# A change to a kernel

A Trainium2 kernel in raw Bass. Each change is traced through the code before it is run; then its result is given, and at the end why.

## The inputs

From the reference program:

~~~python
D_MODEL = 2048
BATCH = 1
SEQ = 256
DEPTH = 1
HEAD_DIM = 128
N_MEM = 256
GRID_W = 64
DIL_PAIRS = ((128, 1), (512, 4), (2048, 16))
A_HEADS_PER_GROUP = 2
A_HEADS = A_HEADS_PER_GROUP * len(DIL_PAIRS)
A_BLOCK = 64
B_Q_HEADS = 6
B_KV_HEADS = 2
B_QBLOCK = 128
ROPE_THETA = 10000.0
C_HEADS = 4
N_BRANCH = 3
REL_BUCKETS = 32
REL_MAX_DIST = 1024
D_FF = -(-8 * D_MODEL // (3 * 256)) * 256
EPS = 1e-6
NEG = -1e30
A_W = A_HEADS * HEAD_DIM
A_OUT_W = A_HEADS_PER_GROUP * HEAD_DIM
B_QW = B_Q_HEADS * HEAD_DIM
B_KVW = B_KV_HEADS * HEAD_DIM
C_W = C_HEADS * HEAD_DIM
IN_SPLITS = (A_W, A_W, A_W, B_QW, B_KVW, B_KVW, C_W, N_BRANCH * D_MODEL)
IN_W = sum(IN_SPLITS)
CHUNK = 64
Q_BLOCK = 2 * CHUNK
MIX_WIDTH = D_MODEL
ATTN_WIDTH = MIX_WIDTH // 2
ATTN_HEADS = 8
ATTN_HEAD_DIM = ATTN_WIDTH // ATTN_HEADS
LRU_WIDTH = MIX_WIDTH - ATTN_WIDTH
LRU_BLOCKS = 8
LRU_BLOCK_DIM = LRU_WIDTH // LRU_BLOCKS
CONV_WIDTH = 4
LRU_C = 8.0
OFF_Q = 0
OFF_K = OFF_Q + ATTN_WIDTH
N_ADA = 6
def setup_inputs(seed=0):
    out = dict(first_inputs(seed))
    for name, value in second_inputs(seed + 1).items():
        if name != "x":
            out[name + "_2"] = value
    return out
def setup_inputs(seed=0):
    import zlib
    import numpy as np
    out = dict(_drawn_inputs(seed))
    spreads = {}
    factors = {'g_mix': 3.485,
     'g_qa': 5.034,
     'g_ka': 5.51,
     'g_qb': 6.414,
     'g_kb': 6.907,
     'g_mem': 5.092,
     'g_qc': 6.806,
     'g_kc': 7.192,
     'conv_b_2': 19.491,
     'lru_b_a_2': 64.0,
     'lru_b_x_2': 64.0,
     'g_attn_out_2': 105.819,
     'g_lru_out_2': 111.903,
     'g_ffn': 5.381,
     'b_ada_2': 4.89,
     'g_mix_2': 3.933,
     'g_ffn_2': 17.398}
    for name, (base, spread) in spreads.items():
        noise = np.random.default_rng([zlib.crc32(name.encode()), seed]).standard_normal(out[name].shape)
        drawn = base * np.exp(spread * noise) if base else spread * noise
        out[name] = __import__('jax').numpy.asarray(drawn.astype(out[name].dtype))
    for name, factor in factors.items():
        out[name] = (out[name] * factor).astype(out[name].dtype)
    return out
~~~

## The kernel

This version passes the check below. Parts that the changes do not touch are left out, as marked.

~~~python
import math
import numpy as np
import concourse.bass as bass
from concourse import mybir
F32 = mybir.dt.float32
F32R = mybir.dt.float32r
U32 = mybir.dt.uint32
ALU = mybir.AluOpType
ACT = mybir.ActivationFunctionType
AX = mybir.AxisListType
P = 128
D = 2048
SEQ = 256
TOK = SEQ // P
KT = D // P
# ... lines 16 to 18 left out
SCALE = 1.0 / math.sqrt(HD)
# ... lines 20 to 22 left out
D_FF = 5632
# ... lines 24 to 32 left out
TOPK = 16
BUCKETS, MAX_DIST = 32, 1024
# ... lines 35 to 65 left out
C_GMEM, C_GMIX, C_GFFN, C_GMIX2, C_GFFN2 = (16 * i for i in range(5))
# ... lines 67 to 73 left out
C_GATT = C_GLRU + 8
C_BF = C_GATT + 8
NCOLS = C_BF + 1
FOLD_MEM, FOLD_X, FOLD_O, FOLD_M, FOLD_FFN, FOLD_MIX2, FOLD_ATT, FOLD_LRU, FOLD_PEER = 0, 4, 8, 11, 15, 19, 27, 29, 31
SIGNALS = {
# ... lines 79 to 91 stand in the diff
    "chunk_out": "ACT: chunks out of PSUM", "head_ms": "DVE: heads' mean squares", "head_root": "ACT: their roots",
    "head_n": "DVE: chunks normed", "head_tr": "PE: chunks turned", "head_T": "DVE: turned chunks out of PSUM",
    "att_s": "PE: heads' scores", "att_m": "DVE: maxima", "att_e": "ACT: exponentials (two a head)",
    "att_t": "PE: turned probabilities", "att_p": "DVE: these out of PSUM", "att_v": "PE: outputs",
    "att_o": "DVE: outputs out of PSUM", "cmb_d": "DVE: groups' maxima compared", "cmb_e": "ACT: their exponentials",
    "o_ready": "DVE: dilated groups joined", "gate_st": "DMA: gate chunks in DRAM",
    "gl_in0": "DMA: gate in ring slot 0", "gl_in1": "slot 1", "gl_in2": "slot 2", "gl_in3": "slot 3",
    "gated": "DVE: branch chunks gated", "merge": "DVE: chunks merged", "wo_out": "DVE: chunks of w_o added to x",
# ... lines 100 to 133 left out
def program(nc, t):
# ... lines 135 to 138 left out
    raw = at("raw", [P, 4, 2048], F32, 0)
    hi = at("hi", [P, 4, 2048], F32R, 32 * K)
    lo = at("lo", [P, 4, 2048], F32R, 64 * K)
    XO = 96 * K
    x = at("x", [P, TOK, D], F32, XO)
    hTh = at("hTh", [P, KT, SEQ], F32R, 112 * K)
    hTl = at("hTl", [P, KT, SEQ], F32R, 128 * K)
    A = 144 * K
    memraw = at("memraw", [P, TOK, D], F32, 112 * K)
    memTh = at("memTh", [P, KT, SEQ], F32R, A)
    memTl = at("memTl", [P, KT, SEQ], F32R, A + 16 * K)
# ... lines 150 to 157 left out
    fold = at("fold", [P, 2, 4, SEQ], F32, A + 45 * K)
# ... lines 159 to 162 left out
    tabs = at("tabs", [32, 6], F32, A + 38 * K)
    oneh = at("oneh", [32, 512], F32, A + 32 * K)
    dmask = at("dmask", [6, 512], F32, A + 34 * K)
    bvec = at("bvec", [6, 512], F32, A + 36 * K)
# ... lines 167 to 235 left out
    CO = A + 57 * K
    ident = at("ident", [P, P], F32, CO)
# ... lines 238 to 240 left out
    cols = at("cols", [P, NCOLS], F32, CO + 2 * K)
# ... lines 242 to 252 left out
    warm = small("warm", [P, 1])
# ... lines 254 to 271 left out
    ps = nc.alloc_psum_tensor("ps", [P, 8, 512], F32)
    def pair(b):
        return ps[:, b:b + 2, :]
    def quarters(b):
        return ps[:, b:b + 2, :].rearrange("p b (k t) -> p (b k) t", t=SEQ)
# ... lines 277 to 280 left out
    def fold_bank(f):
        if FOLD_ATT <= f < FOLD_LRU:
            return 6
        return 4 if FOLD_M <= f < FOLD_FFN else 4 + 2 * (f % 2)
# ... lines 285 to 291 left out
    def sem(name):
        if name not in sems:
            assert name in SIGNALS, name
            sems[name] = nc.alloc_semaphore(name)
        return sems[name]
    raw_in = [sem(f"raw_in{s}") for s in range(4)]
    hi_done, lo_done, piece_used = sem("hi_done"), sem("lo_done"), sem("piece_used")
    head_quads = [0, 2, 3, 4, 5, 6, 7]
    ADA_IN = [sem("ada_in0"), sem("ada_in1")]
    with nc.Block() as block:
# ... lines 302 to 325 stand in the diff
                load(t["w_merge"], n + Q_BRANCH, n)
            with sp.Fori(0, 3 * FF_GROUPS) as n:
                load(t["w_ffn"], n + Q_FFN, n)
            with sp.Fori(0, Q_PEER - Q_IN2) as n:
                load(t["w_second"], n + Q_IN2, n)
            with sp.Fori(0, 2 * PEER_GROUPS) as n:
                load(t["w_peer"], n + Q_PEER, n)
            def store(k, cut):
                sp.dma_start(t["out"].rearrange("(k p) d -> p k d", p=P)[:, k, cut], x[:, k, cut])\
                    .then_inc(sem("out_st"), 16)
            sp.wait_ge(sem("final"), 1)
            store(0, slice(1536, D))
            sp.wait_ge(sem("final"), 2)
            store(0, slice(0, 1536))
            sp.wait_ge(sem("final"), 3)
            store(1, slice(1536, D))
            sp.wait_ge(sem("final_act"), 1)
            store(1, slice(0, 1536))
            sp.wait_ge(sem("out_st"), 64)
        @block.gpsimd
        def _(pool):
            def rest_piece(q, s):
                pool.wait_ge(hi_done, 4 * q + (s + 1))
                if not isinstance(q, int) or q >= 1:
# ... lines 350 to 356 stand in the diff
            pool.dma_start(gb[:, 0, :], t["g_qb"].to_broadcast([P, HD])).then_inc(sem("const_in"), 16)
            pool.dma_start(gb[:, 1, :], t["g_kb"].to_broadcast([P, HD])).then_inc(sem("const_in"), 16)
            pool.wait_ge(sem("bvec"), 1)
            pool.dma_start(bias_d, bvec[:]).then_inc(sem("bias_st"), 16)
            pool.wait_ge(sem("bias_st"), 16)
# ... lines 362 to 377 left out
            pool.wait_ge(lo_done, 4 * (Q_BRANCH + 1))
# ... lines 379 to 413 left out
            def rest_halves(q, s):
# ... lines 415 to 417 left out
                for k in range(2):
                    half = slice(1024 * k, 1024 * k + 1024)
# ... lines 420 to 463 left out
            def add_picks(h, k):
                pool.wait_ge(sem(f"w_add{k}"), 16 * TOPK * h)
                for n in range(TOPK):
                    to = bass.IndirectOffsetOnAxis(ap=cell[:, k, h, n:n + 1], axis=0)
# ... lines 468 to 495 left out
            def load_weights(g):
                pool.wait_ge(sem("peer_product"), g)
                at0 = slice(512 * g, 512 * g + 512) if isinstance(g, int) else bass.ds(g * 512, 512)
                pool.dma_start(wc[:, 0], w_d[:, at0].rearrange("(k p) n -> p k n", p=P)).then_inc(sem("wc_in0"), 16)
# ... lines 500 to 505 left out
        @block.scalar
        def _(act):
            def round_piece(q, s):
                act.wait_ge(raw_in[s], 16 * q + 16)
                if not isinstance(q, int) or q >= 1:
                    act.wait_ge(piece_used, 4 * q + (s - 3))
# ... lines 512 to 518 stand in the diff
                        act.wait_ge(sem("sq_done"), n - 1)
                    nc.scalar.activation(gst[:, k], src[:, k, 512 * c:512 * c + 512], ACT.Square,
                                         accum_out=sq[:, k, c:c + 1]).then_inc(sem("sq_done"), 1)
            def norm(src, f0, dst_t, held):
                act.wait_ge(sem("ms_done"), 2)
                nc.scalar.activation(rstd[:, 0, :], ssum[:], ACT.Sqrt).then_inc(sem("root_done"), 1)
                act.wait_ge(sem("rstd_done"), 2)
                def scaled(c):
                    for k in range(TOK):
                        cut = slice(512 * c, 512 * c + 512)
                        nc.scalar.activation(src[:, k, cut], src[:, k, cut], ACT.Copy, scale=rstd[:, 1, k:k + 1])\
                            .then_inc(sem("xn_done"), 1)
                scaled(0)
# ... lines 532 to 540 stand in the diff
                nc.scalar.activation(rstd[:, 0, m:m + 1], ssum[:, m:m + 1], ACT.Sqrt).then_inc(sem("root_done"), 1)
                act.wait_ge(sem("rstd_done"), n + 1)
            def tile_scaled(m, c, dst, turned):
                if m == 1:
                    act.wait_ge(sem("fold_tr"), turned + c + 1)
                cut = slice(512 * c, 512 * c + 512)
                nc.scalar.activation(dst[:, cut], x[:, m, cut], ACT.Copy, scale=rstd[:, 1, m:m + 1])\
                    .then_inc(sem("xn_done"), 1)
            def tile_hi(f0, m, g):
                act.wait_ge(sem("fold_t"), f0 + 4 * m + g + 1)
                nc.scalar.copy(hTh[:, 4 * g:4 * g + 4, tile_cut(m)], tile_bank(g)).then_inc(sem("fold_hi"), 1)
# ... lines 552 to 579 stand in the diff
                    ins = nc.scalar.activation(dst(k), ps[:, b + k, :], ACT.Copy, scale=rmem[:, 1, k:k + 1])
                ins.then_inc(sem("chunk_out"), 1)
            def between_scales_and_folds():
                round_piece(1, 3)
                act.wait_ge(piece_used, 4)
                memory_out(lambda k: gst[:, k, :], 0)
                round_piece(2, 0)
                round_piece(2, 1)
# ... lines 588 to 602 left out
            for q in range(Q_GATES):
# ... lines 604 to 609 left out
                if q in head_quads:
                    n = head_quads.index(q)
                    if n == 1:
                        act.wait_ge(sem("fold_lo"), FOLD_O)
                    if n >= 2:
                        act.wait_ge(sem("head_tr"), n)
                    if n >= 1:
                        nc.scalar.copy(stage[:], pair(2 * (q % 2))).then_inc(sem("chunk_out"), 1)
                    act.wait_ge(sem("head_ms"), n + 1)
                    nc.scalar.activation(hss[:, 1, :], hss[:, 0, :], ACT.Sqrt).then_inc(sem("head_root"), 1)
# ... lines 620 to 622 left out
                else:
                    dst = vAB[:, :, 4 * (q - 8):4 * (q - 8) + 4, :]
# ... lines 625 to 651 left out
                    act.wait_ge(sem("fold_tr"), FOLD_M)
# ... lines 653 to 687 left out
            act.wait_ge(sem("ms_done"), 3)
            nc.scalar.activation(rstd[:, 0, :], ssum[:], ACT.Sqrt).then_inc(sem("root_done"), 1)
            ffn_fold_hi(3)
            def silu(g):
                first = isinstance(g, int) and g == 0
                act.wait_ge(piece_used, 4 * Q_FFN + 4 if first else 12 * g + 4 * Q_FFN)
# ... lines 694 to 708 left out
            def ffn_hi(b, to):
                act.wait_ge(sem("ffn_tr"), b + 1)
                nc.scalar.copy(to[:], quarters(4)).then_inc(sem("ffn_hi"), 1)
# ... lines 712 to 727 left out
            def tile_square(u, n, m, c):
                if n >= 1:
                    act.wait_ge(sem("sq_done"), 8 * u + n - 1)
                nc.scalar.activation(gst[:, n % 2], x[:, m, 512 * c:512 * c + 512], ACT.Square, accum_out=sq[:, m, c:c + 1])\
                    .then_inc(sem("sq_done"), 1)
            def mix_square(m, c):
# ... lines 734 to 740 stand in the diff
            for c in range(4):
                mix_square(0, c)
            tile_root(3, 0)
            for c in range(4):
                tile_scaled(0, c, xn2, FOLD_MIX2)
            mix_square(1, 0)
            tile_hi(FOLD_MIX2, 0, 0)
            round_piece(Q_IN2, 1)
# ... lines 749 to 777 left out
            def attention_root():
                act.wait_ge(sem("ms2"), 1)
                nc.scalar.activation(rstd[:, 0, :], ssum[:], ACT.Sqrt).then_inc(sem("ms2_root"), 1)
# ... lines 781 to 793 left out
            def decays(half):
                tiles = range(4 * half, 4 * half + 4)
# ... lines 796 to 808 left out
            for c in range(IN_CHUNKS):
# ... lines 810 to 850 left out
                        act.wait_ge(sem("fold_lo"), FOLD_LRU)
                    if c == 0:
                        act.wait_ge(sem("fold_lo"), FOLD_ATT)
                    nc.scalar.copy(stage[:], pair(2 * (c % 2))).then_inc(sem("in_out"), 1)
                else:
                    half = 0 if c == 2 else 512
# ... lines 857 to 876 left out
            act.wait_ge(sem("fold_t"), FOLD_LRU + 2)
# ... lines 878 to 903 left out
                    act.wait_ge(sem("fold_lo"), FOLD_PEER + 8)
# ... lines 905 to 970 left out
                act.wait_ge(sem("sq_done"), 8 * 5 + 5 + k)
                nc.scalar.activation(gst[:, k], x[:, k, 1536:D], ACT.Square, accum_out=sq[:, k, 3:4])\
                    .then_inc(sem("sq_done"), 1)
            def end_root(k):
                act.wait_ge(sem("ms_done"), 8 + k)
                nc.scalar.activation(rstd[:, 0, k:k + 1], ssum[:, k:k + 1], ACT.Sqrt).then_inc(sem("root_done"), 1)
# ... lines 977 to 984 left out
        def _(dve):
# ... lines 986 to 991 left out
            def rest_piece(q, s):
                dve.wait_ge(hi_done, 4 * q + (s + 1))
                if not isinstance(q, int) or q >= 1:
                    dve.wait_ge(piece_used, 4 * q + (s - 3))
                V.tensor_tensor(lo[:, s, :], raw[:, s, :], hi[:, s, :].bitcast(F32), ALU.subtract).then_inc(lo_done, 1)
# ... lines 997 to 999 left out
            def fold_lo(f, dst, at0):
                dve.wait_ge(sem("fold_hi"), f + 1)
                V.tensor_tensor(dst[0][:, at0:at0 + 4, :], fold[:, f % 2], dst[1][:, at0:at0 + 4, :].bitcast(F32),
                                ALU.subtract).then_inc(sem("fold_lo"), 1)
            def fold_ready(f, turned):
                if turned is not None:
                    dve.wait_ge(sem("fold_tr"), turned)
                if f >= 2:
                    dve.wait_ge(sem("fold_hi"), f - 1)
                    dve.wait_ge(sem("fold_lo"), f - 1)
            def mean_squares(u):
                dve.wait_ge(sem("sq_done"), 8 * u + 8)
                step(V.tensor_reduce(ssum[:], sq[:], AX.X, ALU.add))
                V.tensor_scalar(ssum[:], ssum[:], 1.0 / D, EPS, ALU.mult, ALU.add).then_inc(sem("ms_done"), 1)
            def one_over_root(u):
                dve.wait_ge(sem("root_done"), u + 1)
                to = rmem if u == 0 else rstd
                V.reciprocal(to[:, 1, :], to[:, 0, :]).then_inc(sem("rstd_done"), 1)
# ... lines 1018 to 1037 stand in the diff
                V.tensor_scalar(ssum[:, m:m + 1], ssum[:, m:m + 1], 1.0 / D, EPS, ALU.mult, ALU.add)\
                    .then_inc(sem("ms_done"), 1)
            def tile_rstd(u, m):
                n = 2 * (u - 3) + 3 + m
                dve.wait_ge(sem("root_done"), n + 1)
                V.reciprocal(rstd[:, 1, m:m + 1], rstd[:, 0, m:m + 1]).then_inc(sem("rstd_done"), 1)
            def tile_gain(f0, m, g, shift, turned):
                dve.wait_ge(sem("fold_tr"), turned + 4 * m + g + 1)
                for k in range(4):
                    kt = 4 * g + k
                    ins = V.tensor_scalar(tile_bank(g)[:, k], tile_bank(g)[:, k], gmod[:, kt:kt + 1],
                                          modT[:, shift, kt:kt + 1], ALU.mult, ALU.add)
                ins.then_inc(sem("fold_t"), 1)
            def tile_lo(f0, m, g):
                dve.wait_ge(sem("fold_hi"), f0 + 4 * m + g + 1)
                part = (slice(None), slice(4 * g, 4 * g + 4), tile_cut(m))
# ... lines 1054 to 1075 stand in the diff
            rest_piece(1, 1)
            dve.wait_ge(sem("const_in"), 16 * 10)
            dve.wait_ge(sem("bias_mm"), 1)
            V.tensor_tensor(bvec[:, ::-1], ps[0:6, 7, :], dmask[:], ALU.add).then_inc(sem("bvec"), 1)
            stats(1)
# ... lines 1081 to 1087 stand in the diff
                dve.wait_ge(sem("chunk_out"), q + 1)
                if q == 0:
                    dve.wait_ge(sem("fold_lo"), FOLD_O)
                h8 = (gst if q == 0 else stage)[:].rearrange("p k (h d) -> p (k h) d", d=HD)
                s8 = stage2[:].rearrange("p k (h d) -> p (k h) d", d=HD)
# ... lines 1093 to 1120 left out
            def head_out(q):
# ... lines 1122 to 1125 left out
                for k in range(4):
# ... lines 1127 to 1131 left out
                    if h < 16:
                        scale = 1.0 if 6 <= h < 12 else SCALE
# ... lines 1134 to 1165 left out
            def attention_part(slot):
                h, part = divmod(slot, 3)
                if part == 0:
                    dve.wait_ge(sem("att_s"), h + 1)
                    if h < A_HEADS:
                        dve.wait_ge(sem(f"hank_in{h % 2}"), 16 * (h // 2 + 1))
                        for m in range(TOK):
                            half = ps[:, 4, SEQ * m:SEQ * m + SEQ]
# ... lines 1174 to 1216 left out
                    V.tensor_copy(fold[:, f % 2], quarters(fold_bank(f))).then_inc(sem("fold_t"), 1)
# ... lines 1218 to 1238 left out
                V.tensor_scalar(fold[:, f % 2], quarters(fold_bank(f)), 0.5, None, ALU.mult).then_inc(sem("fold_t"), 1)
# ... lines 1240 to 1244 left out
            def ada_piece(a, j, u, first):
                dve.wait_ge(ADA_IN[j % 2], 64 * a + 16 * (j // 2 + 1))
                acc = adaacc[:, u]
                for k in range(2):
                    m = 2 * j + k
                    col = cs[:, m:m + 1]
# ... lines 1251 to 1269 left out
            def ffn_fold(g):
                f = FOLD_FFN + g
                fold_ready(f, f + 1)
                for k in range(4):
                    kt = 4 * g + k
                    ins = V.tensor_scalar(fold[:, f % 2, k], quarters(fold_bank(f))[:, k],
                                          cols[:, C_GFFN + kt:C_GFFN + kt + 1], None, ALU.mult)
                ins.then_inc(sem("fold_t"), 1)
# ... lines 1278 to 1440 left out
            def fold_attention(g):
                f = FOLD_ATT + g
                fold_ready(f, f + 1)
                for k in range(4):
                    col = cols[:, C_GATT + 4 * g + k:C_GATT + 4 * g + k + 1]
                    ins = V.tensor_scalar(fold[:, f % 2, k], quarters(fold_bank(f))[:, k], col, None, ALU.mult)
                ins.then_inc(sem("fold_t"), 1)
# ... lines 1448 to 1493 left out
                        dve.wait_ge(sem("fold_tr"), FOLD_ATT)
# ... lines 1495 to 1531 left out
            def gated_output(n):
                half = slice(4 * n, 4 * n + 4)
# ... lines 1534 to 1537 left out
            for n in range(12):
                q, s = divmod(4 * Q_OUT2 + n, 4)
                if n in OUT_DONE:
# ... lines 1541 to 1545 left out
                    cut = slice(512 * c, 512 * c + 512)
# ... lines 1547 to 1567 left out
                    ins.then_inc(sem("fold_t"), 1)
# ... lines 1569 to 1607 left out
                    dve.wait_ge(sem("fold_tr"), FOLD_PEER + 8 - 2)
# ... lines 1609 to 1642 left out
            for k in range(TOK):
                pairs = top[:, k].rearrange("p (h e) n -> p h e n", e=2)
                first = pairs[:, :, 0].rearrange("p h (n o) -> p h n o", o=1).to_broadcast([P, 8, TOPK, TOPK])
                step(V.tensor_copy(second_key, pairs[:, :, 1]))
                second = second_key.rearrange("p h (o n) -> p h o n", o=1).to_broadcast([P, 8, TOPK, TOPK])
# ... lines 1648 to 1756 left out
            def last_chunk(c, k0, k1):
                cut = slice(512 * c, 512 * c + 512)
# ... lines 1759 to 1762 left out
            def gained(c):
                dve.wait_ge(sem("sq_done"), 8 * 5 + 2 * c + 2)
                cut = slice(512 * c, 512 * c + 512)
                gain = gfin[c // 2][:, 512 * (c % 2):512 * (c % 2) + 512].rearrange("p (o n) -> p o n", o=1)\
                    .to_broadcast([P, TOK, 512])
                step(V.tensor_tensor(x[:, :, cut], x[:, :, cut], gain, ALU.mult))
            def end_mean(k):
                dve.wait_ge(sem("sq_done"), 8 * 5 + 7 + k)
                step(V.tensor_reduce(ssum[:, k:k + 1], sq[:, k], AX.X, ALU.add))
                V.tensor_scalar(ssum[:, k:k + 1], ssum[:, k:k + 1], 1.0 / D, EPS, ALU.mult, ALU.add)\
                    .then_inc(sem("ms_done"), 1)
# ... lines 1774 to 1783 left out
            def others(c):
                cut = slice(512 * c, 512 * c + 512)
# ... lines 1786 to 1806 left out
            final_chunk(1)
        @block.tensor
        def _(pe):
            T = nc.tensor
            def split_products(out, th, tl, stat, s, cut, start, stop):
# ... lines 1812 to 1823 stand in the diff
                                             slice(512 * k, 512 * k + 512), s == 0 and k == 0, s == 3 and k == 3)
                ins.then_inc(piece_used, 1)
            def down_piece(q, s, b, th, tl, half=None):
                pe.wait_ge(lo_done, 4 * q + (s + 1))
                for m in range(TOK):
                    for k in range(4):
                        ins = split_products(ps[:, b + m, :], th, tl, (slice(None), k, slice(P * m, P * m + P)), s,
                                             slice(512 * k, 512 * k + 512), k == 0, k == 3)
                    if m == 0 and half is not None:
                        ins.then_inc(half, 1)
                ins.then_inc(piece_used, 1)
            def turn(b, tiles):
                for k in range(4):
                    for m in range(TOK):
                        ins = T.transpose(quarters(b)[:, k, P * m:P * m + P], tiles(k, m), ident[:])
                return ins
# ... lines 1840 to 1846 stand in the diff
                    T.matmul(ps[:, 2, 0:P], ones[:], ones[:], start=True, stop=True)
            def norm_turn(f0, g, src, u):
                if u == 0:
                    pe.wait_ge(sem(f"mem_in{g}"), 16)
                else:
                    pe.wait_ge(sem("xn_done"), 2 * g + 2)
                fold_turn(f0 + g, lambda k, m: src[:, m, P * (4 * g + k):P * (4 * g + k) + P])
            def tile_turn(f0, m, g, src, u):
                pe.wait_ge(sem("xn_done"), 8 * (u - 2) + 4 * m + g + 1)
                if m == 1:
                    pe.wait_ge(sem("fold_lo"), f0 + g + 1)
                for k in range(4):
                    ins = T.transpose(tile_bank(g)[:, k], src[:, P * (4 * g + k):P * (4 * g + k) + P], ident[:])
                ins.then_inc(sem("fold_tr"), 1)
            def tile_products(b, m, th, tl, at0, wh, wl, start, stop, mid=None):
                for k in range(4):
# ... lines 1863 to 1865 left out
                    cut = slice(512 * k, 512 * k + 512)
# ... lines 1867 to 1870 left out
            def normed_quad(f0, u, q, src, first):
                turned = lambda g: lambda: tile_turn(f0, 1, g, src, u)
                mid = {2: turned(0), 3: turned(2)}
                end = {2: turned(1), 3: turned(3)}
                for m in range(TOK):
                    for s in range(4):
                        if m == 0:
                            pe.wait_ge(lo_done, 4 * q + (s + 1))
                        pe.wait_ge(sem("fold_lo"), f0 + 4 * m + s + 1)
                        wh, wl = first if s == 0 else (hi[:, s], lo[:, s])
                        ins = tile_products(m, m, hTh, hTl, 4 * s, wh, wl, s == 0, s == 3, mid.get(s) if m == 0 else None)
                        if m == 1:
                            ins.then_inc(piece_used, 1)
                        elif s in end:
                            end[s]()
# ... lines 1886 to 1916 stand in the diff
                if n >= 1:
                    pe.wait_ge(sem("head_T"), n)
                else:
                    pe.wait_ge(sem("fold_t"), FOLD_O)
                src = gst if n == 0 else stage
# ... lines 1922 to 1962 left out
                        pe.wait_ge(sem("fold_lo"), FOLD_O)
# ... lines 1964 to 1988 left out
            for n in range(12):
# ... lines 1990 to 1992 left out
                    pe.wait_ge(sem("fold_lo"), FOLD_O + part + 1)
                if n == 2:
                    pe.wait_ge(sem("fold_t"), FOLD_M)
# ... lines 1996 to 2000 left out
                for k in range(4):
                    kt = 4 * part + k
# ... lines 2003 to 2011 left out
            def ada_sum(a, b, u):
# ... lines 2013 to 2015 left out
                for k in range(2):
                    half = slice(512 * k, 512 * k + 512)
# ... lines 2018 to 2033 left out
                    pe.wait_ge(sem("fold_lo"), FOLD_M + s + 1)
# ... lines 2035 to 2038 left out
                    pe.wait_ge(sem("fold_t"), FOLD_FFN + 1)
# ... lines 2040 to 2055 left out
                pe.wait_ge(sem("fold_lo"), FOLD_FFN + s + 1)
# ... lines 2057 to 2063 left out
            pe.wait_ge(sem("fold_t"), FOLD_MIX2)
# ... lines 2065 to 2118 left out
                    pe.wait_ge(sem("fold_lo"), FOLD_ATT)
# ... lines 2120 to 2183 left out
                    pe.wait_ge(sem("fold_t"), FOLD_ATT + 1)
                turn(fold_bank(FOLD_ATT + g), lambda k, m: att2[:, m, 4 * g + k]).then_inc(sem("fold_tr"), 1)
# ... lines 2186 to 2218 left out
            for n, (c, g) in enumerate(OUT_PIECES[:12]):
# ... lines 2220 to 2223 left out
                    pe.wait_ge(sem("fold_t"), FOLD_LRU)
                if c == 0:
                    pe.wait_ge(sem("fold_lo"), FOLD_ATT + g + 1)
                pe.wait_ge(lo_done, 4 * q + s + 1)
                th, tl = (attTh, attTl) if g < 2 else (hTh, hTl)
# ... lines 2229 to 2244 left out
            for m in range(TOK):
                for s in range(4):
                    if m == 0:
                        pe.wait_ge(lo_done, 4 * (Q_PQ - 1) + s + 1)
                    th, tl = (attTh, attTl) if s < 2 else (hTh, hTl)
# ... lines 2250 to 2261 left out
                    pe.wait_ge(sem("fold_lo"), FOLD_PEER + 8)
# ... lines 2263 to 2359 left out
def _tables():
    eye = np.eye(P, dtype=np.float32)
    d = np.arange(-255, 257, dtype=np.int64)
    half = BUCKETS // 2
# ... lines 2364 to 2368 left out
    oneh = (bucket[None, :] == np.arange(BUCKETS)[:, None]).astype(np.float32)
# ... lines 2370 to 2381 left out
    return {"ident": eye, "anti": eye[::-1], "iota": np.tile(np.arange(P, dtype=np.float32), (P, 1)),
# ... lines 2383 to 2391 left out
def kernel(**inputs):
# ... lines 2393 to 2400 left out
    first = np.concatenate([_wide(w_mem)] + [_wide(a) for a in (
# ... lines 2402 to 2405 left out
    gate, up = _wide(v["w_ffn_in"][0][:, :D_FF]), _wide(v["w_ffn_in"][0][:, D_FF:])
# ... lines 2407 to 2415 left out
    second = np.concatenate([q2[0], k2[0], v2[0], q2[1], k2[1], v2[1], lx[0], lx[1], ly[0], ly[1],
                             np.stack([out2[c, g] for c, g in OUT_PIECES]), _wide(v["peer_w_q_2"][0])])
# ... lines 2418 to 2423 left out
    cols = np.zeros((P, NCOLS), np.float32)
    for at0, name in ((C_GMEM, "g_mem"), (C_GMIX, "g_mix"), (C_GFFN, "g_ffn"), (C_GMIX2, "g_mix_2"), (C_GFFN2, "g_ffn_2")):
        cols[:, at0:at0 + 16] = _columns(v[name][0])
    for at0, n, name in ((0, 6, "g_qa"), (6, 6, "g_ka"), (12, 4, "g_qc"), (16, 4, "g_kc")):
# ... lines 2428 to 2430 left out
    for at0, name in ((C_CONVB, "conv_b_2"), (C_BA, "lru_b_a_2"), (C_BX, "lru_b_x_2"), (C_LAM, "lru_lambda_2"),
                      (C_GLRU, "g_lru_out_2"), (C_GATT, "g_attn_out_2")):
# ... lines 2433 to 2451 left out
~~~

## The check

Each version is built for the chip and then run in the instruction-level simulator with its race detector on. The run must end, and the outputs must be finite and agree with the reference within bounds. A version can fail by a data race, a semaphore race, a deadlock, NaN or inf, wrong values, a read of memory that it has not written, or a refusal by the build. The simulator fills memory that was never written with NaN and refuses most reads of bytes that still belong to an earlier tile.

## Change 1, to the kernel above

~~~diff
--- before.py
+++ after.py
@@ -79,13 +79,15 @@
     "raw_in0": "DMA: piece in slot 0 is loaded (16 each)", "raw_in1": "slot 1", "raw_in2": "slot 2", "raw_in3": "slot 3",
     "hi_done": "ACT: pieces rounded", "lo_done": "DVE or Pool: pieces whose rest is there",
     "piece_used": "PE: pieces whose products are done",
-    "ident_in": "DMA: identity", "mem_in0": "DMA: memory, columns 0-511", "mem_in1": "DMA: memory, columns 512-1023",
+    "ident_in": "DMA: identity", "mem_in0": "DMA: memory, columns 256-511", "mem_in1": "DMA: memory, columns 512-1023",
     "mem_in2": "DMA: memory, columns 1024-1535", "mem_in3": "DMA: memory, the others",
-    "cols_in": "DMA: per-partition constants", "const_in": "DMA: the other constants", "x_in": "DMA: residual stream",
+    "first_in": "DMA: first half of the first piece", "second_in": "DMA: of the second", "mem_half": "DMA: memory, columns 0-255",
+    "first_tr": "PE: first two column tiles of the memory turned", "first_hi": "ACT: leading parts up to the second piece's first half",
+    "first_lo": "DVE: rests up to the second piece's first half", "cols_in": "DMA: per-partition constants", "const_in": "DMA: the other constants", "x_in": "DMA: residual stream",
     "x_back": "DMA: residual stream back in its place", "x_st": "DMA: residual stream in DRAM",
     "bias_mm": "PE: biases by distance", "bvec": "DVE: masked biases", "bias_st": "DMA: biases in DRAM",
     "hank_in0": "DMA: bias of an even head", "hank_in1": "DMA: bias of an odd head",
-    "warm": "ACT: the root's table is loaded", "sq_done": "ACT: sums of squares", "ms_done": "DVE: mean squares",
+    "sq_done": "ACT: sums of squares", "ms_done": "DVE: mean squares",
     "root_done": "ACT: their roots", "rstd_done": "DVE: one over the roots", "xn_done": "ACT: scaled copies",
     "fold_tr": "PE: groups turned", "fold_t": "DVE: groups with gain and shift", "fold_hi": "ACT: groups' leading parts",
     "fold_lo": "DVE: groups' rests", "dve_seq": "DVE: its own earlier instructions",
@@ -302,24 +304,32 @@
         @block.sync
         def _(sp):
             sp.dma_start(ident[:], t["ident"]).then_inc(sem("ident_in"), 16)
-            for c in range(4):
-                cut = slice(512 * c, 512 * c + 512)
-                sp.dma_start(memraw[:, :, cut], t["mem"].rearrange("(k p) d -> p k d", p=P)[:, :, cut])\
-                    .then_inc(sem(f"mem_in{c}"), 16)
+            mem = t["mem"].rearrange("(k p) d -> p k d", p=P)
+            def load_memory(cut, signal):
+                sp.dma_start(memraw[:, :, cut], mem[:, :, cut]).then_inc(sem(signal), 16)
+            def load_halves(c):
+                for k, signal in enumerate((sem("second_in" if c else "first_in"), raw_in[c])):
+                    cut = slice(1024 * k, 1024 * k + 1024)
+                    sp.dma_start(raw[:, c, cut], t["w_first"][c][:, cut]).then_inc(signal, 16)
+                    if c == 0 and k == 0:
+                        load_memory(slice(256, 512), "mem_in0")
+            load_memory(slice(0, 256), "mem_half")
+            load_halves(0)
+            load_memory(slice(512, 1024), "mem_in1")
+            load_halves(1)
+            for c in range(2, 4):
+                load_memory(slice(512 * c, 512 * c + 512), f"mem_in{c}")
                 sp.dma_start(raw[:, c, :], t["w_first"][c]).then_inc(raw_in[c], 16)
-                if c == 0:
-                    sp.dma_start(cols[:], t["cols"]).then_inc(sem("cols_in"), 16)
             def load(src, q, n):
                 for s in range(4):
                     if not isinstance(q, int) or q >= 1:
                         sp.wait_ge(lo_done, 4 * q + (s - 3))
                     sp.dma_start(raw[:, s, :], src[4 * n + s]).then_inc(raw_in[s], 16)
-            sp.wait_ge(lo_done, 1)
-            sp.dma_start(raw[:, 0, :], t["w_first"][4]).then_inc(raw_in[0], 16)
-            sp.dma_start(x[:], t["x"].rearrange("(k p) d -> p k d", p=P)).then_inc(sem("x_in"), 16)
-            for s in range(1, 4):
+            for s in range(4):
                 sp.wait_ge(lo_done, s + 1)
                 sp.dma_start(raw[:, s, :], t["w_first"][4 + s]).then_inc(raw_in[s], 16)
+                if s == 1:
+                    sp.dma_start(x[:], t["x"].rearrange("(k p) d -> p k d", p=P)).then_inc(sem("x_in"), 16)
             with sp.Fori(2, Q_BRANCH) as n:
                 load(t["w_first"], n, n)
             with sp.Fori(0, Q_FFN - Q_BRANCH) as n:
@@ -350,7 +360,7 @@
                     pool.wait_ge(piece_used, 4 * q + (s - 3))
                 nc.gpsimd.tensor_tensor(lo[:, s, :], raw[:, s, :], hi[:, s, :].bitcast(F32), ALU.subtract)\
                     .then_inc(lo_done, 1)
-            pool.wait_ge(sem("mem_in2"), 16)
+            pool.wait_ge(sem("mem_in1"), 16)
             for dst, src in ((tabs, "rel_bias"), (oneh, "oneh"), (dmask, "dmask"), (anti, "anti"), (cs, "c"),
                              (iota, "iota"), (causal, "causal"), (rope, "rope")):
                 pool.dma_start(dst[:], t[src]).then_inc(sem("const_in"), 16)
@@ -512,7 +522,7 @@
                 nc.scalar.copy(hi[:, s, :], raw[:, s, :]).then_inc(hi_done, 1)
             def squares(u, c, src):
                 if u and c == 2:
-                    nc.scalar.activation(warm[:], ident[:, 0:1], ACT.Sqrt).then_inc(sem("warm"), 1)
+                    nc.scalar.activation(warm[:], ident[:, 0:1], ACT.Sqrt)
                 for k in range(TOK):
                     n = 8 * u + 2 * c + k
                     if n >= 2:
@@ -532,9 +542,17 @@
                 scaled(1)
                 held()
                 for g in range(4):
-                    fold_hi(f0 + g, dst_t, 4 * g)
+                    gained_hi(f0 + g, dst_t, 4 * g, C_GMIX)
                     if g < 2:
                         scaled(g + 2)
+            def gained(f, dst, at0, col, k0, k1):
+                for k in range(k0, k1):
+                    ins = nc.scalar.activation(dst[:, at0 + k, :], quarters(fold_bank(f))[:, k], ACT.Copy,
+                                               scale=cols[:, col + at0 + k:col + at0 + k + 1])
+                return ins
+            def gained_hi(f, dst, at0, col):
+                act.wait_ge(sem("fold_tr"), f + 1)
+                gained(f, dst, at0, col, 0, 4).then_inc(sem("fold_hi"), 1)
             def tile_root(u, m):
                 n = 2 * (u - 3) + 3 + m
                 act.wait_ge(sem("ms_done"), n + 1)
@@ -552,28 +570,46 @@
             def fold_hi(f, dst, at0):
                 act.wait_ge(sem("fold_t"), f + 1)
                 nc.scalar.copy(dst[:, at0:at0 + 4, :], fold[:, f % 2]).then_inc(sem("fold_hi"), 1)
+            act.dma_start(cols[:], t["cols"]).then_inc(sem("cols_in"), 16)
             act.wait_ge(sem("ident_in"), 16)
-            nc.scalar.activation(warm[:], ident[:, 0:1], ACT.Sqrt).then_inc(sem("warm"), 1)
-            for g in range(2):
-                round_piece(0, g)
-                fold_hi(FOLD_MEM + g, memTh, 4 * g)
-            for g in range(2):
-                round_piece(0, 2 + g)
+            nc.scalar.activation(warm[:], ident[:, 0:1], ACT.Sqrt)
+            def round_part(s, k0, k1):
+                return nc.scalar.copy(hi[:, s, k0:k1], raw[:, s, k0:k1])
+            def memory_squares(g):
                 act.wait_ge(sem(f"mem_in{g}"), 16)
                 squares(0, g, memraw)
-            for g in (2, 3):
-                fold_hi(FOLD_MEM + g, memTh, 4 * g)
-            for g in (2, 3):
-                act.wait_ge(sem(f"mem_in{g}"), 16)
-                squares(0, g, memraw)
+            act.wait_ge(sem("cols_in"), 16)
+            act.wait_ge(sem("first_tr"), 1)
+            gained(FOLD_MEM, memTh, 0, C_GMEM, 0, 2).then_inc(sem("first_hi"), 1)
+            act.wait_ge(sem("first_in"), 16)
+            round_part(0, 0, 512).then_inc(sem("first_hi"), 1)
+            round_part(0, 512, 1024).then_inc(sem("first_hi"), 1)
+            act.wait_ge(sem("fold_tr"), 1)
+            gained(FOLD_MEM, memTh, 0, C_GMEM, 2, 4).then_inc(sem("fold_hi"), 1)
+            act.wait_ge(raw_in[0], 16)
+            round_part(0, 1024, 2048).then_inc(hi_done, 1)
+            gained_hi(FOLD_MEM + 1, memTh, 4, C_GMEM)
+            act.wait_ge(sem("second_in"), 16)
+            round_part(1, 0, 1024).then_inc(sem("first_hi"), 1)
+            act.wait_ge(raw_in[1], 16)
+            round_part(1, 1024, 2048).then_inc(hi_done, 1)
+            act.wait_ge(sem("mem_half"), 16)
+            memory_squares(0)
+            gained_hi(FOLD_MEM + 2, memTh, 8, C_GMEM)
+            round_piece(0, 2)
+            memory_squares(1)
+            gained_hi(FOLD_MEM + 3, memTh, 12, C_GMEM)
+            round_piece(0, 3)
+            memory_squares(2)
+            memory_squares(3)
             round_piece(1, 0)
             act.wait_ge(sem("ms_done"), 1)
             nc.scalar.activation(rmem[:, 0, :], ssum[:], ACT.Sqrt).then_inc(sem("root_done"), 1)
+            round_piece(1, 1)
             act.wait_ge(sem("x_in"), 16)
             for c in range(4):
                 squares(1, c, x)
-                if c % 2:
-                    round_piece(1, 1 + c // 2)
+            round_piece(1, 2)
             def memory_out(dst, b):
                 act.wait_ge(sem("rstd_done"), 1)
                 for k in range(TOK):
@@ -734,7 +770,7 @@
                 act.wait_ge(sem("x_sum"), X_TILES + 4 * m + c + 1)
                 tile_square(3, 4 * m + c, m, c)
             act.wait_ge(sem("sq_done"), 8 * 3)
-            nc.scalar.activation(warm[:], ident[:, 0:1], ACT.Sqrt).then_inc(sem("warm"), 1)
+            nc.scalar.activation(warm[:], ident[:, 0:1], ACT.Sqrt)
             act.wait_ge(raw_in[0], 16 * Q_IN2 + 16)
             act.wait_ge(sem("ada_used"), 8 * ADA_SPLITS)
             nc.scalar.copy(hi2[:], raw[:, 0, :]).then_inc(hi_done, 1)
@@ -1018,20 +1054,18 @@
             def stats(u):
                 mean_squares(u)
                 one_over_root(u)
-            def folds(f0, scale_at, between):
-                for g in range(4):
-                    f = f0 + g
-                    fold_ready(f, f + 1)
-                    for k in range(4):
-                        kt = 4 * g + k
-                        ins = V.tensor_scalar(fold[:, f % 2, k], quarters(fold_bank(f))[:, k],
-                                              cols[:, scale_at + kt:scale_at + kt + 1], None, ALU.mult)
-                    ins.then_inc(sem("fold_t"), 1)
-                    if g >= 1:
-                        fold_lo(f - 1, (hTl, hTh), 4 * g - 4)
-                        between(g - 1)
-                fold_lo(f0 + 3, (hTl, hTh), 12)
-                between(3)
+            def gained_lo(f, dst, at0, col, k0, k1):
+                for k in range(k0, k1):
+                    ins = V.scalar_tensor_tensor(dst[0][:, at0 + k, :], quarters(fold_bank(f))[:, k],
+                                                 cols[:, col + at0 + k:col + at0 + k + 1],
+                                                 dst[1][:, at0 + k, :].bitcast(F32), ALU.mult, ALU.subtract)
+                return ins
+            def gained_group(f, dst, at0, col):
+                dve.wait_ge(sem("fold_hi"), f + 1)
+                gained_lo(f, dst, at0, col, 0, 4).then_inc(sem("fold_lo"), 1)
+            def turned_free(f):
+                dve.wait_ge(sem("fold_lo"), f)
+                dve.sem_inc(sem("fold_t"), 4)
             def tile_mean(u, m, squares):
                 dve.wait_ge(sem("sq_done"), 8 * u + squares)
                 step(V.tensor_reduce(ssum[:, m:m + 1], sq[:, m], AX.X, ALU.add))
@@ -1054,22 +1088,30 @@
                 V.tensor_tensor(hTl[part], tile_bank(g), hTh[part].bitcast(F32), ALU.subtract).then_inc(sem("fold_lo"), 1)
             step(V.memset(ones[:], 1.0))
             V.tensor_copy(onesr[:], ones[:, 0:1]).then_inc(sem("onesr_in"), 1)
+            def rest_part(s, k0, k1):
+                return V.tensor_tensor(lo[:, s, k0:k1], raw[:, s, k0:k1], hi[:, s, k0:k1].bitcast(F32), ALU.subtract)
+            mT = (memTl, memTh)
             dve.wait_ge(sem("cols_in"), 16)
-            for g in range(4):
-                f = FOLD_MEM + g
-                fold_ready(f, f + 1)
-                for k in range(4):
-                    ins = V.tensor_scalar(fold[:, f % 2, k], quarters(fold_bank(f))[:, k],
-                                          cols[:, C_GMEM + 4 * g + k:C_GMEM + 4 * g + k + 1], None, ALU.mult)
-                ins.then_inc(sem("fold_t"), 1)
-                if g < 2:
-                    rest_piece(0, g)
-                    fold_lo(f, (memTl, memTh), 4 * g)
-                if g == 1:
-                    rest_piece(0, 2)
-            fold_lo(FOLD_MEM + 2, (memTl, memTh), 8)
+            dve.wait_ge(sem("first_hi"), 1)
+            gained_lo(FOLD_MEM, mT, 0, C_GMEM, 0, 2).then_inc(sem("first_lo"), 1)
+            dve.wait_ge(sem("first_hi"), 2)
+            rest_part(0, 0, 512).then_inc(sem("first_lo"), 1)
+            dve.wait_ge(sem("first_hi"), 3)
+            rest_part(0, 512, 1024).then_inc(sem("first_lo"), 1)
+            dve.wait_ge(sem("fold_hi"), 1)
+            gained_lo(FOLD_MEM, mT, 0, C_GMEM, 2, 4).then_inc(sem("fold_lo"), 1)
+            dve.wait_ge(hi_done, 1)
+            rest_part(0, 1024, 2048).then_inc(lo_done, 1)
+            gained_group(FOLD_MEM + 1, mT, 4, C_GMEM)
+            dve.wait_ge(sem("first_hi"), 4)
+            rest_part(1, 0, 1024).then_inc(sem("first_lo"), 1)
+            dve.wait_ge(hi_done, 2)
+            rest_part(1, 1024, 2048).then_inc(lo_done, 1)
+            gained_group(FOLD_MEM + 2, mT, 8, C_GMEM)
+            rest_piece(0, 2)
+            gained_group(FOLD_MEM + 3, mT, 12, C_GMEM)
             rest_piece(0, 3)
-            fold_lo(FOLD_MEM + 3, (memTl, memTh), 12)
+            turned_free(FOLD_X)
             mean_squares(0)
             rest_piece(1, 0)
             one_over_root(0)
@@ -1081,7 +1123,11 @@
             rest_piece(1, 2)
             rest_piece(1, 3)
             rest_piece(2, 0)
-            folds(FOLD_X, C_GMIX, lambda g: rest_piece(2, 1) if g == 0 else None)
+            for g in range(4):
+                gained_group(FOLD_X + g, (hTl, hTh), 4 * g, C_GMIX)
+                if g == 1:
+                    rest_piece(2, 1)
+            turned_free(FOLD_O)
             rest_piece(2, 2)
             def head_norm(q):
                 n = head_quads.index(q)
@@ -1812,12 +1858,18 @@
                 T.matmul(out, th[stat], hi[:, s, cut], start=start, stop=False)
                 T.matmul(out, th[stat], lo[:, s, cut], start=False, stop=False)
                 return T.matmul(out, tl[stat], hi[:, s, cut], start=False, stop=stop)
-            def wide_piece(q, s, b, th=None, tl=None, second_pair=None):
+            def wide_piece(q, s, b, th=None, tl=None, mid=None, halves=()):
                 th, tl = (hTh, hTl) if th is None else (th, tl)
-                pe.wait_ge(lo_done, 4 * q + (s + 1))
+                if not halves:
+                    pe.wait_ge(lo_done, 4 * q + (s + 1))
                 for k in range(4):
-                    if k == 2 and second_pair is not None:
-                        pe.wait_ge(sem("fold_lo"), second_pair)
+                    if k < len(halves):
+                        pe.wait_ge(sem("first_lo"), halves[k])
+                    if k == 2 and mid is not None:
+                        mid()
+                    if k == 2 and halves:
+                        pe.wait_ge(sem("fold_lo"), s + 1)
+                        pe.wait_ge(lo_done, s + 1)
                     for m in range(TOK):
                         ins = split_products(ps[:, b + m, :], th, tl,
                                              (slice(None), 4 * s + k, slice(P * m, P * m + P)), s,
@@ -1840,7 +1892,7 @@
             def fold_turn(f, tiles):
                 free = f if FOLD_M <= f < FOLD_FFN else f - 1
                 if free >= 1:
-                    pe.wait_ge(sem("fold_t"), free)
+                    pe.wait_ge(sem("fold_lo" if f < FOLD_O else "fold_t"), free)
                 turn(fold_bank(f), tiles).then_inc(sem("fold_tr"), 1)
             def kept_running(n):
                 for _ in range(n):
@@ -1886,31 +1938,40 @@
             pe.wait_ge(sem("onesr_in"), 1)
             kept_running(9)
             pe.wait_ge(sem("ident_in"), 16)
-            def bias_by_distance(s):
-                if s == 3:
-                    pe.wait_ge(sem("const_in"), 16 * 10)
-                    pe.wait_ge(sem("fold_t"), FOLD_X)
-                    T.matmul(ps[0:6, 7, :], tabs[:], oneh[:], start=True, stop=True).then_inc(sem("bias_mm"), 1)
-            norm_turn(FOLD_MEM, 0, memraw, 0)
-            kept_running(10)
-            norm_turn(FOLD_MEM, 1, memraw, 0)
-            kept_running(8)
-            for s in range(4):
+            def bias_by_distance():
+                pe.wait_ge(sem("const_in"), 16 * 10)
+                pe.wait_ge(sem("fold_lo"), FOLD_X)
+                T.matmul(ps[0:6, 7, :], tabs[:], oneh[:], start=True, stop=True).then_inc(sem("bias_mm"), 1)
+            def first_turn_half(k0):
+                for k in (k0, k0 + 1):
+                    for m in range(TOK):
+                        ins = T.transpose(quarters(fold_bank(FOLD_MEM))[:, k, P * m:P * m + P],
+                                          memraw[:, m, P * k:P * k + P], ident[:])
+                return ins
+            pe.wait_ge(sem("mem_half"), 16)
+            first_turn_half(0).then_inc(sem("first_tr"), 1)
+            kept_running(6)
+            pe.wait_ge(sem("mem_in0"), 16)
+            first_turn_half(2).then_inc(sem("fold_tr"), 1)
+            kept_running(4)
+            pe.wait_ge(sem("first_lo"), 1)
+            wide_piece(0, 0, 0, memTh, memTl, mid=lambda: norm_turn(FOLD_MEM, 1, memraw, 0), halves=(2, 3))
+            norm_turn(FOLD_MEM, 2, memraw, 0)
+            pe.wait_ge(sem("fold_lo"), FOLD_MEM + 2)
+            wide_piece(0, 1, 0, memTh, memTl, halves=(4,))
+            norm_turn(FOLD_MEM, 3, memraw, 0)
+            for s in (2, 3):
                 pe.wait_ge(sem("fold_lo"), FOLD_MEM + s + 1)
                 wide_piece(0, s, 0, memTh, memTl)
+            def x_turns(g):
+                norm_turn(FOLD_X, g, x, 1)
+                norm_turn(FOLD_X, g + 1, x, 1)
+            for s in range(4):
+                if s == 2:
+                    pe.wait_ge(sem("bvec"), 1)
+                wide_piece(1, s, 2, memTh, memTl, mid=(lambda: x_turns(2 * s - 4)) if s >= 2 else None)
                 if s == 0:
-                    norm_turn(FOLD_MEM, 2, memraw, 0)
-                    norm_turn(FOLD_MEM, 3, memraw, 0)
-                bias_by_distance(s)
-            for s in range(4):
-                wide_piece(1, s, 2, memTh, memTl)
-                if s == 1:
-                    pe.wait_ge(sem("bvec"), 1)
-                    norm_turn(FOLD_X, 0, x, 1)
-                    norm_turn(FOLD_X, 1, x, 1)
-                if s == 2:
-                    norm_turn(FOLD_X, 2, x, 1)
-                    norm_turn(FOLD_X, 3, x, 1)
+                    bias_by_distance()
             def head_turn(q):
                 n = head_quads.index(q)
                 pe.wait_ge(sem("head_n"), n + 1)
~~~

### Trace

**Step 1. The diff, hunk by hunk.**
- Signals: `warm` goes; `first_in`, `second_in`, `mem_half`, `first_tr`, `first_hi`, `first_lo` come.
- SP: memory and the first two `raw` slots arrive in parts; `cols` leaves the queue; x loads after `lo_done` 2.
- Pool: constants wait on `mem_in1`.
- ACT: `squares` drops its increment; `norm` uses `gained_hi` (PSUM banks 4-7 straight to F32R); new prologue; last `warm` loses its signal.
- DVE: `folds` goes; `gained_lo`, `gained_group`, `turned_free` come; new prologue and x groups.
- PE: `wide_piece` gets `mid`, `halves`; `fold_turn` waits on `fold_lo` for f < 8; new prologue.

**Step 2. Loads and raw slots.** Does any `raw_in` count slip? Slot 0's halves signal `first_in` and `raw_in[0]`, 16 each, so `raw_in[0]` still reaches 16 for piece 0 and 32 for piece 1. Slot 1 is alike with `second_in`. Slot 0 is reloaded after `lo_done` 1, put on `rest_part(0, 1024, 2048)`. Both earlier DVE parts precede it on one FIFO queue, and ACT's reads are covered because DVE waited `first_hi` 2, 3 and `hi_done` 1. Slot 1 is covered by `first_hi` 4 and `hi_done` 2. Closed.

**Step 3. Counts of the new semaphores.** ACT raises `first_hi` to 1 (gained tiles 0-1), 2 and 3 (slot 0 quarters), 4 (slot 1 half). DVE waits 1, 2, 3, 4 in that order and raises `first_lo` to match. PE waits 1, then `halves=(2, 3)` at k=0 and k=1, then `halves=(4,)` for slot 1, whose half covers k=0 and k=1. At k=2, `fold_lo` s+1 and `lo_done` s+1 cover the rest. For s=1, `memTh` columns 4-7 need `fold_lo` 2, waited just before the call. Each of these has one incrementing engine.

**Step 4. PSUM banks in the first group.** Could PE turn tiles 2-3 while ACT reads tiles 0-1 in the same bank? `quarters(b)` puts two 256-wide tiles in a 512-wide bank, so tiles 0-1 are bank 4 and tiles 2-3 bank 5. The Trainium skill's PSUM page says different banks run clean. DVE's read of bank 4 follows `first_hi` 1, and ACT's next PSUM read is bank 5. DVE reads bank 5 after `fold_hi` 1, while ACT next reads banks 6-7. Products go to banks 0-1; `kept_running` writes bank 2, which nobody reads then.

**Step 5. Bank reuse.** `fold_turn(2)` waits `fold_lo` 1, `fold_turn(3)` waits 2, `fold_turn(4)` waits 3, up to f=7 with 6. `fold_lo` f+1 comes after DVE's read, which itself waited `fold_hi` f+1 after ACT's read. Thus both readers of group f-2 have finished. The bias product in bank 7 waits `fold_lo` 4; DVE reads it for `bvec`; PE waits `bvec` at s=2, before f=5 overwrites banks 6-7. Closed by `pe.wait_ge(sem("bvec"), 1)`.

**Step 6. Is there a cycle in the prologue?** ACT: `gained_hi(1)` needs `fold_tr` 2, given in the `mid` of `wide_piece(0,0)`, which needs `first_lo` 3 and the load behind `mem_in1`. That precedes on ACT and DVE. `fold_tr` 3 needs `fold_lo` 1 and `lo_done` 1, given by DVE from `fold_hi` 1 and `hi_done` 1. `fold_tr` 4 needs `first_lo` 4, `lo_done` 2, `fold_lo` 2, all from ACT instructions already issued before `gained_hi(3)`. DVE then waits `fold_hi` 3, `hi_done` 3, `fold_hi` 4, `hi_done` 4, the order in which ACT gives them. `sq_done` 8 follows, then `hi_done` 5, `ms_done` 1, `root_done` 1. No cycle.

**Step 7. The second piece and x.** ACT's `round_piece(1, 1)` needs `piece_used` 2; `round_piece(1, 2)` needs 3. PE: `wide_piece(1,0)` on `lo_done` 5, bias on `const_in` 160, `wide_piece(1,1)` on `lo_done` 6, then `bvec`. DVE gives `bvec` after `rest_piece(1,1)` and `bias_mm`, then `stats(1)`, then `lo_done` 7. `wide_piece(1,2)` stops at k=2 for `xn_done` 2 and 4, which `scaled(0)`, `scaled(1)` give without needing PE beyond `rstd_done` 2. ACT's held part needs `piece_used` 4, 5, 6, all earlier on PE. `x_turns(2)` in `wide_piece(1,3)` needs `lo_done` 8, `xn_done` 6 and 8, and `fold_lo` 5 and 6. ACT gives `scaled(2)` after group 4 and `scaled(3)` after group 5; DVE gives both groups after `rest_piece(2,0)`, whose `hi_done` 9 is in the held part. The lambda reads `s` within the same trip. No cycle.

**Step 8. `fold_t`.** Old total after memory and x was 8. `turned_free(4)` and `turned_free(8)` add 4 each after waiting `fold_lo` 4 and 8. Later waits start at 7 (f=8's `free`) and `FOLD_O` = 8, so counts agree, and 8 now means all turned banks have been read by both engines. All increments come from DVE in queue order. The `fold` buffer's first write now is f=8; `fold_ready` asks `fold_hi` 7 and `fold_lo` 7, which arrive.

**Step 9. Overlaid memory.** `memraw` and `hTh` share 112K. The first `hTh` write is ACT's `gained_hi(FOLD_X)`, after `fold_tr` 5 (memory turns done) and after `ms_done` 2 (memory squares done). `hTl` starts at 128K, past `memraw`'s 16K. x at 96K begins where `lo` ends, and squares wait `x_in`. `memory_squares(0)` waits both `mem_half` and `mem_in0`.

**Step 10. Operand legality and values.** `scalar_tensor_tensor` has one PSUM tensor, one SBUF tensor and a [P,1] pointer scalar, all starting at partition 0; the Vector engine permits one tensor from PSUM. It gives psum·gain − hi, with hi the rounded psum·gain from ACT, the former split. `cols` is read by both engines after `cols_in`, now loaded from the ACT queue. Closed.

**Step 11. `warm` without a signal.** Is the rewrite of `warm` unordered? Nobody reads it, and between the writes ACT waits on its own later `sq_done` increments, which complete after it on a FIFO engine. No printed line waits on `warm`.

**Step 12. Removed parameter.** `second_pair` has no printed caller; callers in omitted lines cannot be checked. `folds` likewise. `dve.sem_inc` is a builder call that no printed line used before.

**Step 13. Weighing.** No printed line leads to a race, cycle or wrong count. The riskiest new access is the split first group, closed by tiles 0-1 and 2-3 lying in separate banks and by `fold_lo` before reuse. The residue is unseen callers and builder acceptance. The forecast is a pass.

Verdict before the run: it passes the check (chance of passing: 87 in 100).

### Result

The version passed the check. It also gave the right result on a Trainium2 chip.

## Why change 1 passed

A near version failed with a semaphore race:

~~~text
SemaphoreRace: Activation (I-1618) waits for semaphore $111 first_in >= 16, which can be met by SP (I-178) (incremented it to 16) and also by SP (I-182) (incremented it to 32): on hardware the wait may pass after either.
~~~

From that version to this one (the hunks that bear on the fault; 4 others are left out):

~~~diff
--- before.py
+++ after.py
@@ -82,5 +82,5 @@
     "ident_in": "DMA: identity", "mem_in0": "DMA: memory, columns 256-511", "mem_in1": "DMA: memory, columns 512-1023",
     "mem_in2": "DMA: memory, columns 1024-1535", "mem_in3": "DMA: memory, the others",
-    "first_in": "DMA: first halves of the first two pieces", "mem_half": "DMA: memory, columns 0-255",
+    "first_in": "DMA: first half of the first piece", "second_in": "DMA: of the second", "mem_half": "DMA: memory, columns 0-255",
     "first_tr": "PE: first two column tiles of the memory turned", "first_hi": "ACT: leading parts up to the second piece's first half",
     "first_lo": "DVE: rests up to the second piece's first half", "cols_in": "DMA: per-partition constants", "const_in": "DMA: the other constants", "x_in": "DMA: residual stream",
@@ -309,5 +309,5 @@
                 sp.dma_start(memraw[:, :, cut], mem[:, :, cut]).then_inc(sem(signal), 16)
             def load_halves(c):
-                for k, signal in enumerate((sem("first_in"), raw_in[c])):
+                for k, signal in enumerate((sem("second_in" if c else "first_in"), raw_in[c])):
                     cut = slice(1024 * k, 1024 * k + 1024)
                     sp.dma_start(raw[:, c, cut], t["w_first"][c][:, cut]).then_inc(signal, 16)
@@ -590,5 +590,5 @@
             round_part(0, 1024, 2048).then_inc(hi_done, 1)
             gained_hi(FOLD_MEM + 1, memTh, 4, C_GMEM)
-            act.wait_ge(sem("first_in"), 32)
+            act.wait_ge(sem("second_in"), 16)
             round_part(1, 0, 1024).then_inc(sem("first_hi"), 1)
             act.wait_ge(raw_in[1], 16)
~~~

The place where the change could most easily break is the pair of half loads in `load_halves`: two first halves, both sent from SP, both awaited by ACT. The line that keeps them apart is `for k, signal in enumerate((sem("second_in" if c else "first_in"), raw_in[c])):`. Slot 0's first half alone raises `first_in` to 16, and slot 1's alone raises `second_in` to 16, so each `wait_ge(..., 16)` can be met by one DMA only.

The near version put both halves on `first_in`, with waits for 16 and 32 on ACT. Nothing printed makes SP hold the second load until the first wait has passed or the first load has landed. The message says that the wait for 16 can be met by SP (I-178), to 16, and by SP (I-182), to 32. The DMA page of the Trainium skill gives the ground: a DMA's engines finish independently, so two DMAs in flight on one semaphore can fill a count before the first has landed. ACT could then round part of slot 0 too early.

Change 1 also drops the `warm` increments; the message does not name them. The turned groups are kept safe by the `fold_lo` wait in `fold_turn`.

The trace in hindsight. The forecast was right. Step 2 comes nearest to the decisive line: it records that slot 0's halves signal `first_in` and `raw_in[0]`, and that slot 1 is alike with `second_in`. It counts totals and does not say why the two first halves need separate semaphores. Step 3's "Each of these has one incrementing engine" concerns `first_hi` and `first_lo` and holds.

Step 7 is loose on `bvec`: "DVE gives `bvec` after `rest_piece(1,1)` and `bias_mm`" omits the `const_in` wait, which is also there, without harm.

Step 12 rested on left-out lines: other callers of `second_pair` and `folds`, and the builder's acceptance of `dve.sem_inc`. Step 7 also leaned on `held`, and the call of `norm` that binds it is not printed. The pass settles those doubts for the checker, and the chip run gave the right result.

To carry over. When one load is split into several DMAs that may be in flight together, check that each part awaited separately has its own semaphore, or that the next part is issued only after the earlier wait has passed or the earlier part has landed.
